# A change to a kernel

A Trainium2 kernel in raw Bass. Each change is traced through the code before it is run; then its result is given, and at the end why.

## The inputs

From the reference program:

~~~python
D_MODEL = 1024
BATCH = 1
SEQ = 128
DEPTH = 1
DEC_BATCH = 1
DEC_SEQ = 512
PAST_LEN = 256
GRID_W = 64
D_MIX = D_MODEL
D_LRU = D_MIX // 2
LRU_BLOCKS = 8
LRU_BW = D_LRU // LRU_BLOCKS
LRU_C = 8.0
CONV_W = 4
CONV_LEFT = 2
D_HGRN = D_MIX - D_LRU
HG_HEADS = 4
HG_DK = D_HGRN // HG_HEADS
HG_DV = D_HGRN // HG_HEADS
CHUNK = 16
N_EXPERTS = 16
EC_CAPACITY_FACTOR = 2
D_EXPERT = D_MODEL
N_MOD = 6
IN_SIZES = (D_LRU, D_LRU, D_HGRN, D_HGRN, D_HGRN, D_HGRN, D_HGRN)
D_IN = sum(IN_SIZES)
EPS = 1e-6
kernel_name = "hybrid_rglru_hgrn2_ec_moe_diffusion_step"
_drawn_inputs = setup_inputs
def setup_inputs(seed: int = 0) -> dict:
    key = jax.random.key(seed)
    ks = jax.random.split(key, 32)
    f32 = jnp.float32
    nrm = lambda k, shape, s: jax.random.normal(k, shape, f32) * s
    u = jax.random.uniform(ks[14], (DEPTH, 2, D_LRU), f32, minval=0.9, maxval=0.999)
    a0 = u ** (1.0 / LRU_C)
    return {
        "x_prompt": nrm(ks[0], (BATCH, SEQ, D_MODEL), 1.0),
        "x_sample": nrm(ks[1], (DEC_BATCH, DEC_SEQ, D_MODEL), 1.0),
        "state_lru": nrm(ks[2], (DEC_BATCH, DEPTH, 2, D_LRU), 0.5),
        "state_hgrn": nrm(ks[3], (DEC_BATCH, DEPTH, 2, HG_HEADS, HG_DK, HG_DV), 0.5),
        "c": nrm(ks[4], (DEC_BATCH, D_MODEL), 1.0),
        "c_ctx": nrm(ks[5], (D_MODEL,), 1.0),
        "w_ada": nrm(ks[6], (DEPTH, D_MODEL, N_MOD * D_MODEL), 0.5 * D_MODEL ** -0.5),
        "b_ada": nrm(ks[7], (DEPTH, N_MOD * D_MODEL), 0.01),
        "norm_mix": 1.0 + nrm(ks[8], (DEPTH, D_MODEL), 0.02),
        "w_in": nrm(ks[9], (DEPTH, D_MODEL, D_IN), D_MODEL ** -0.5),
        "conv_w": nrm(ks[10], (DEPTH, CONV_W, D_LRU), CONV_W ** -0.5),
        "conv_b": nrm(ks[11], (DEPTH, D_LRU), 0.01),
        "lru_wa": nrm(ks[12], (DEPTH, 2, LRU_BLOCKS, LRU_BW, LRU_BW), LRU_BW ** -0.5),
        "lru_ba": nrm(ks[13], (DEPTH, 2, D_LRU), 0.01),
        "lru_wx": nrm(ks[15], (DEPTH, 2, LRU_BLOCKS, LRU_BW, LRU_BW), LRU_BW ** -0.5),
        "lru_bx": nrm(ks[16], (DEPTH, 2, D_LRU), 0.01),
        "lru_lambda": jnp.log(a0) - jnp.log1p(-a0),
        "norm_lru": 1.0 + nrm(ks[17], (DEPTH, D_LRU), 0.02),
        "hgrn_gamma": nrm(ks[18], (2, DEPTH + 1, D_HGRN), 0.5),
        "norm_hgrn": 1.0 + nrm(ks[19], (DEPTH, HG_DV), 0.02),
        "w_out": nrm(ks[20], (DEPTH, D_MIX, D_MODEL), D_MIX ** -0.5),
        "norm_ffn": 1.0 + nrm(ks[21], (DEPTH, D_MODEL), 0.02),
        "w_router": nrm(ks[22], (DEPTH, D_MODEL, N_EXPERTS), D_MODEL ** -0.5),
        "w_gate": nrm(ks[23], (DEPTH, N_EXPERTS, D_MODEL, D_EXPERT), D_MODEL ** -0.5),
        "w_up": nrm(ks[24], (DEPTH, N_EXPERTS, D_MODEL, D_EXPERT), D_MODEL ** -0.5),
        "w_down": nrm(ks[25], (DEPTH, N_EXPERTS, D_EXPERT, D_MODEL), D_EXPERT ** -0.5),
        "norm_final": 1.0 + nrm(ks[26], (D_MODEL,), 0.02),
    }
def setup_inputs(seed=0):
    import zlib
    import numpy as np
    out = dict(_drawn_inputs(seed))
    spreads = {}
    factors = {'state_lru': 4.627,
     'state_hgrn': 8.0,
     'norm_mix': 3.513,
     'lru_ba': 8.0,
     'lru_bx': 8.0,
     'norm_lru': 8.0,
     'norm_hgrn': 8.0,
     'norm_ffn': 7.726,
     'norm_final': 2.785}
    for name, (base, spread) in spreads.items():
        noise = np.random.default_rng([zlib.crc32(name.encode()), seed]).standard_normal(out[name].shape)
        drawn = base * np.exp(spread * noise) if base else spread * noise
        out[name] = __import__('jax').numpy.asarray(drawn.astype(out[name].dtype))
    for name, factor in factors.items():
        out[name] = (out[name] * factor).astype(out[name].dtype)
    return out
~~~

## The kernel

This version passes the check below. Parts that the changes do not touch are left out, as marked.

~~~python
import numpy as np
import concourse.bass as bass
from concourse import mybir
from contextlib import ExitStack
F32 = mybir.dt.float32
I32 = mybir.dt.int32
U32 = mybir.dt.uint32
ALU = mybir.AluOpType
ACT = mybir.ActivationFunctionType
AX = mybir.AxisListType
P = 128
D = 1024
KT = D // P
TS, TP = 512, 128
T = TS + TP
NT = T // P
# ... lines 17 to 22 left out
NE = 16
CS, CP = 2 * TS // NE, 2 * TP // NE
CE = CS + CP
PAIRS = NE // 2
EPS = 1e-6
SLOTS = 6
# ... lines 29 to 44 left out
SLOT_OF, TURNS = {}, [0] * SLOTS
for _what, _slot in LOADS:
    SLOT_OF[_what] = (_slot, TURNS[_slot])
# ... lines 48 to 58 left out
USE = {item: n for n, item in enumerate(HEAD0 + [item for fill in FILL for item in fill])}
N_USE = len(USE)
UNITS = 2 * HEADS
ADA_UNIT = {0: 4, 1: 6, 3: 8, 5: 10}
Y_ORDER = [4, 5, 6, 0, 1, 2, 3, 7]
def program(nc, x_prompt, x_sample, state_lru, state_hgrn, c, c_ctx, w_ada, b_ada, norm_mix, w_in,
            conv_w, conv_b, lru_wa, lru_ba, lru_wx, lru_bx, lru_lambda, norm_lru, hgrn_gamma,
            norm_hgrn, w_out, norm_ffn, w_router, w_gate, w_up, w_down, norm_final,
# ... lines 67 to 73 stand in the diff
        def sb(name, shape, dt=F32):
            return ctx.enter_context(nc.sbuf_tensor(name, shape, dt))
        def sem(name):
            return ctx.enter_context(nc.semaphore(name))
# ... lines 78 to 81 left out
        reg_c = sb("reg_c", [P, 6400])
        reg_d = sb("reg_d", [P, 5120])
        reg_e = sb("reg_e", [P, 2048])
        o_sum = sb("o_sum", [P, T])
        state_out = sb("state_out", [P, P])
        ident = sb("ident", [P, P])
        causal = sb("causal", [P, P], I32)
        ones = sb("ones", [P, P])
        pv = sb("pv", [P, N_PARAM])
# ... lines 91 to 98 stand in the diff
        cs = sb("cs", [P, KT, 2])
        sp = sb("sp", [P, 6, 8])
        lb = sb("lb", [P, 8])
# ... lines 102 to 105 left out
        decay = sb("decay", [P, NT])
        stat = sb("stat", [P, 4, NT])
        w_rt = sb("w_rt", [P, KT, NE])
# ... lines 109 to 120 stand in the diff
        x_tok = reg_c[:, 0:NT * D].rearrange("p (i d) -> p i d", i=NT)
        yT_rows = reg_b[:, :].rearrange("p (i d) -> p i d", i=NT)
        prow = reg_d[:, 0:2 * P]
# ... lines 124 to 137 left out
        raw = [[reg_d[:, s * 2560 + m * T:s * 2560 + (m + 1) * T] for m in range(4)] for s in range(2)]
        scT = reg_e[:, 0:T]
# ... lines 140 to 157 stand in the diff
        hid_p = reg_b[:, 2304:2304 + 512]
        hsT = reg_b[:, 2816:2816 + D].rearrange("p (k n) -> p k n", k=KT)
        hpT = reg_b[:, 3840:3840 + 512].rearrange("p (m q) -> p m q", m=4)
        xg_s = reg_c[:, 0:D]
# ... lines 162 to 172 stand in the diff
                a = 512 + 256 * turned + P * (at % 2)
                return p67[:, a:a + P]
            a = P + 512 * turned + P * (at % 2)
            return p45[:, a:a + P]
        s_par, s_wbd, s_consts = sem("params_loaded"), sem("gate_weights_loaded"), sem("consts_made")
# ... lines 178 to 180 left out
        freed = [sem(f"ring_freed{s}") for s in range(SLOTS)]
# ... lines 182 to 184 left out
        ada_ps, ada_add, mods_done = sem("mods_turned"), sem("mods_added"), sem("mods_done")
        rows_ps, rows_cp, rows_st = sem("mod_rows_turned"), sem("mod_rows_ready"), sem("mod_rows_stored")
# ... lines 187 to 190 left out
        full = sem("pa_full")
        empty = [sem("pa0_empty"), sem("pa1_empty")]
# ... lines 193 to 207 left out
        o_ps, o_done = sem("outputs_ps"), sem("outputs_added")
        st_dma = sem("state_stored")
# ... lines 210 to 224 stand in the diff
        out_done, out_free = sem("out_rows_done"), sem("out_rows_free")
        added = [[sem(f"sample_rows_added{e}"), sem(f"prompt_rows_added{e}")] for e in range(2)]
# ... lines 227 to 234 left out
        def cols(name, a=0, b=None):
            n = ROWS_OF[name] if b is None else b
            return pv[:, ROW0[name] + a:ROW0[name] + n]
# ... lines 238 to 253 left out
        def _(sp_eng):
            for i in range(NT):
                src = x_sample[0, i * P:(i + 1) * P, :] if i < NT - 1 else x_prompt[0]
# ... lines 257 to 282 left out
        def _(pool):
# ... lines 284 to 295 left out
            for g, w in enumerate((lru_wa, lru_wx)):
                for d in range(2):
                    for hf in range(2):
                        src = w[0, d].rearrange("(j h) p e -> h p j e", h=2)[hf]
# ... lines 300 to 304 left out
            for u in range(2 * HEADS):
# ... lines 306 to 314 left out
                if u == UNITS - 1:
                    pool.wait_ge(rows_cp, 1)
                    pool.dma_start(mod_rows.rearrange("r (k q) -> (r k) q", q=P), row_turn[:, :]).then_inc(rows_st, 16)
            pool.wait_ge(s_done, 2 * HEADS)
# ... lines 319 to 344 stand in the diff
                        pool.wait_ge(out_done, 3 * i + 5)
# ... lines 346 to 349 left out
                    pool.indirect_dma_start(sum_rows, bass.IndirectOffsetOnAxis(at_s, 0), out_s[CS * e:CS * (e + 1), :], None,
                                            compute_op=ALU.add).then_inc(added[e][0], 16)
                    if e == 0:
                        pool.wait_ge(out_done, 3 * i + 6)
                    pool.indirect_dma_start(sum_rows, bass.IndirectOffsetOnAxis(at_p, 0), out_p[32 * e:32 * e + CP, :], None,
                                            compute_op=ALU.add).then_inc(added[e][1], 16)
# ... lines 356 to 362 left out
        def _(pe):
            def mm(out, lhsT, rhs, start=True, stop=True, **kw):
                return nc.tensor.matmul(out, lhsT, rhs, start=start, stop=stop, **kw)
            def wait_load(what):
                s, turn = SLOT_OF[what]
                pe.wait_ge(loaded[s], 16 * (turn + 1))
                return s
            def wait_pa(n):
                if n < 2:
                    pe.wait_ge(xr_in, n + 1)
                else:
                    pe.wait_ge(empty[n % 2], n // 2)
# ... lines 375 to 494 left out
            def scores(u):
# ... lines 496 to 502 left out
                if u in ADA_UNIT:
# ... lines 504 to 509 stand in the diff
                    dst, at = p45[:, 512 * (n % 2):512 * (n % 2) + P], n * P
                    mm(dst, W[4][:, at:at + P], W[3][:, at:at + P])
# ... lines 512 to 516 left out
            def outputs(u):
                pe.wait_ge(s0_in[u % 2], 16 * (u // 2 + 1))
                pe.wait_ge(s_done, u + 1)
                for n in range(NT):
                    a = n * P
                    pe.wait_ge(sc_done, NT * u + n + 1)
                    r = mm(p67[:, a:a + P], v_tok[:, a:a + P], scT[:, a:a + P], True, n == NT - 1)
                    if n < NT - 1:
# ... lines 525 to 541 stand in the diff
            nc.tensor.transpose(p67[:, P:P + N_MODT], prow[0:N_MODT, P:2 * P], ident[0:N_MODT, 0:N_MODT]).then_inc(pe_cols, 1)
# ... lines 543 to 568 left out
            for u in range(UNITS):
# ... lines 570 to 580 left out
                turn_v(u)
# ... lines 582 to 589 stand in the diff
                    ada_sum(ADA_UNIT[u] + 1)
# ... lines 591 to 596 left out
                if u in ADA_UNIT:
# ... lines 598 to 699 stand in the diff
                            w = wide[:, chunk(m, kh, q * SW // CS)[0], k4, cols]
                            r = mm(dst[rows, cols], xT[:, k, rows], w, k == 0, k == KT - 1)
                    return r
                def prompt_sums(m, kh, xT, dst):
                    for k4 in range(4):
                        k = 4 * kh + k4
                        for q in range(4):
                            half, e = q // 2, q % 2
# ... lines 708 to 710 left out
                            if k4 == 3 and half == 1:
                                r.then_inc(freed[s], 1)
                def rows_p(k, e):
                    return xpT[:, k, e, :]
                def hidden_p(k, e):
                    at = 64 * (k // 4) + 32 * e
                    return hpT[:, k % 4, at:at + CP]
                def turn_sample(half):
# ... lines 719 to 728 stand in the diff
                sample_sums("g", 1, 1, xsT, pa[0]).then_inc(g_ps, 1)
                prompt_sums("g", 1, rows_p, p45[:, 0:512])
# ... lines 731 to 736 left out
                sample_sums("u", 1, 0, xsT, pa[1]).then_inc(u_ps2, 1)
                sample_sums("u", 1, 1, xsT, pa[1]).then_inc(u_ps2, 1)
# ... lines 739 to 760 left out
        def _(act):
            steps = [0]
            def chain(ins):
                steps[0] += 1
                ins.then_inc(act_step, 1)
                act.wait_ge(act_step, steps[0])
            def A(out, in_, f, **kw):
                return nc.scalar.activation(out, in_, f, **kw)
# ... lines 769 to 887 left out
            for u in range(UNITS):
# ... lines 889 to 940 left out
                A(k_tok, p67[:, 0:512], ACT.Copy).then_inc(kt_done, 1)
# ... lines 942 to 944 left out
            act.dma_start(acc[:, 0:NT - 1, :], x_sample[0].rearrange("(i p) d -> p i d", p=P)).then_inc(s_xre, 16)
            act.dma_start(acc[:, NT - 1, :], x_prompt[0]).then_inc(s_xre, 16)
# ... lines 947 to 976 stand in the diff
                    cols_ = slice(half * 512, half * 512 + 512)
                    A(hid_s[:, cols_], pa[0][:, cols_], ACT.Silu).then_inc(silu_done, 1)
                s, turn = chunk("g", 1, 1)
                act.wait_ge(freed[s], i * 2 + turn + 1)
                A(hid_p, p45[:, 0:512], ACT.Silu).then_inc(silu_done, 1)
                for half in range(2):
                    act.wait_ge(ht2_ps, i * 3 + half + 1)
                    A(hsT[:, 4 * half:4 * half + 4, :].rearrange("p k n -> p (k n)"),
                      p67[:, half * 512:half * 512 + 512], ACT.Copy).then_inc(ht2_done, 1)
# ... lines 986 to 995 left out
        def _(dve):
            steps = [0]
            def chain(ins):
                steps[0] += 1
                ins.then_inc(dve_step, 1)
                dve.wait_ge(dve_step, steps[0])
# ... lines 1002 to 1147 left out
            for u in range(UNITS):
# ... lines 1149 to 1177 left out
                weigh(W[5], q, QSCALE)
                if d == 0 and h >= 1:
# ... lines 1180 to 1186 stand in the diff
                        dve.wait_ge(empty[m % 2], m // 2 + 1)
# ... lines 1188 to 1197 left out
                V.tensor_copy(state_out[:, :], p67[:, 3 * P:4 * P]).then_inc(s_done, 1)
                if u in ADA_UNIT:
# ... lines 1200 to 1211 stand in the diff
                                      p45[:, 512 * (n % 2):512 * (n % 2) + P]).then_inc(sc_done, 1)
                dve.wait_ge(o_ps, u + 1)
                if d == 0:
                    V.tensor_copy(o_sum[:, :], p67[:, 0:T]).then_inc(o_done, 1)
                else:
                    dve.wait_ge(o_done, u)
# ... lines 1218 to 1293 stand in the diff
                    hv, cols_ = hid_s[:, half * 512:half * 512 + 512], slice(half * 512, half * 512 + 512)
                    V.tensor_tensor(hv, hv, pa[1][:, cols_], ALU.mult).then_inc(hid_done, 1)
                dve.wait_ge(silu_done, i * 3 + 3)
                s, turn = chunk("u", 1, 1)
                dve.wait_ge(freed[s], i * 2 + turn + 1)
# ... lines 1299 to 1304 stand in the diff
                    V.scalar_tensor_tensor(out_s[:, cols_], pa[1][:, cols_], slot_s[:, 1, bass.ds(i, 1)], g2r[0][:, cols_],
                                           ALU.mult, ALU.mult).then_inc(out_done, 1)
                s, turn = chunk("d", 1, 1)
                dve.wait_ge(freed[s], i * 2 + turn + 1)
                for q in range(4):
                    half, e = q // 2, q % 2
                    rs, cols_ = slice(32 * q, 32 * q + CP), slice(half * 512, half * 512 + 512)
# ... lines 1312 to 1342 left out
~~~

## The check

Each version is built for the chip and then run in the instruction-level simulator with its race detector on. The run must end, and the outputs must be finite and agree with the reference within bounds. A version can fail by a data race, a semaphore race, a deadlock, NaN or inf, wrong values, a read of memory that it has not written, or a refusal by the build. The simulator fills memory that was never written with NaN and refuses most reads of bytes that still belong to an earlier tile.

## Change 1, to the kernel above

~~~diff
--- before.py
+++ after.py
@@ -67,7 +67,7 @@
             y_prompt, y_sample, new_state_lru, new_state_hgrn):
     h_rows = nc.dram_tensor("h_rows", [T, D], F32).ap()
     sum_rows = nc.dram_tensor("sum_rows", [T, D], F32).ap()
-    mod_rows = nc.dram_tensor("mod_rows", [8, D], F32).ap()
+    mod_rows = nc.dram_tensor("mod_rows", [4, D], F32).ap()
     ctx = ExitStack()
     with ctx:
         ctx.enter_context(nc.allow_non_contiguous_dma(reason="small per-head and per-block tiles"))
@@ -91,8 +91,13 @@
         bv = sb("bv", [P, N_MODT])
         mods = sb("mods", [P, N_MODT, 2])
         mix_scale = sb("mix_scale", [P, KT, 2])
-        row_cols = sb("row_cols", [P, 4, 2, KT])
-        row_turn = sb("row_turn", [64, P])
+        row_cols = sb("row_cols", [P, 2, 2, KT])
+        row_turn = sb("row_turn", [32, P])
+        ffn_scale = sb("ffn_scale", [P, KT, 2])
+        w_rs = sb("w_rs", [P, 2, KT, NE])
+        rt_bias = sb("rt_bias", [P, 2, NE])
+        ss_h = sb("ss_h", [P, 2, NT])
+        z_rt = sb("z_rt", [P, 2, NE])
         ada_sb = sb("ada_sb", [P, 2 * P])
         eps = sb("eps", [P, 1])
         hn = sb("hn", [P, T])
@@ -109,12 +114,14 @@
         sm = sb("sm", [P, 2, 4])
         aff = sb("aff", [P, 2, NE])
         slot_s = sb("slot_s", [P, 2, 8])
-        slot_p = sb("slot_p", [32, 8])
         slot_q = sb("slot_q", [P, 8])
-        slot_b = sb("slot_b", [CS, 16])
         row_s = sb("row_s", [P, PAIRS + 1], I32)
         row_p = sb("row_p", [32, PAIRS + 1], I32)
         row_b = sb("row_b", [CS, 16], I32)
+        def ps(name):
+            return ctx.enter_context(nc.psum_tensor(name, [P, 1024], F32))
+        pa = [ps("pa0"), ps("pa1")]
+        p45, p67 = ps("p45"), ps("p67")
         hT = reg_a[:, :].rearrange("p (k t) -> p k t", k=KT)
         acc = reg_a[:, :].rearrange("p (i d) -> p i d", i=NT)
         yT = reg_b[:, :].rearrange("p (k t) -> p k t", k=KT)
@@ -140,18 +147,23 @@
         v_tok = reg_e[:, T:2 * T]
         s0 = [reg_e[:, 1280 + b * P:1280 + (b + 1) * P] for b in range(2)]
         s123 = [reg_e[:, 1536 + b * P:1536 + (b + 1) * P] for b in range(3)]
-        rowv = {(j, g): reg_c[:, (2 * n + g) * D:(2 * n + g + 1) * D]
-                for n, j in ((2, 2), (0, 4), (1, 3)) for g in range(2)}
+        g1r = [reg_c[:, (4 + g) * D:(5 + g) * D] for g in range(2)]
+        g2r = g1r
+        y_tmp = reg_c[:, 2 * D:3 * D]
+        dump = reg_c[:, 3 * D:4 * D]
         h_tok = [reg_d[:, b * D:(b + 1) * D] for b in range(2)]
-        h2T = [reg_d[:, (2 + b) * D:(3 + b) * D] for b in range(2)]
+        accT = [reg_d[:, (2 + b) * D:(3 + b) * D] for b in range(2)]
         nf_row = reg_d[:, 4 * D:5 * D]
         affT = reg_e[0:NE, 0:T]
-        val_s = reg_e[0:NE, 640:704]
-        idx_s = reg_e[0:NE, 704:768].bitcast(U32)
-        idxf_s = reg_e[0:NE, 768:832]
-        val_p = reg_e[0:NE, 832:880]
-        idx_p = reg_e[0:NE, 880:896].bitcast(U32)
-        idxf_p = reg_e[0:NE, 896:944]
+        val_h = [reg_e[0:NE, 640 + 64 * b:704 + 64 * b] for b in range(2)]
+        idx_h = [reg_e[0:NE, 768 + 64 * b:832 + 64 * b].bitcast(U32) for b in range(2)]
+        idf_h = [reg_e[0:NE, 896 + 64 * b:960 + 64 * b] for b in range(2)]
+        first = reg_e[0:NE, 1024:1088].bitcast(I32)
+        val_s = reg_e[0:NE, 1088:1152]
+        val_p = reg_e[0:NE, 1152:1168]
+        idx_p = reg_e[0:NE, 1168:1184].bitcast(U32)
+        idf_p = reg_e[0:NE, 1184:1232]
+        slots_in_s, slots_in_p = pa[1][:, 0:512], pa[1][:, 512:1024]
         xsT = reg_b[:, 0:KT * P].rearrange("p (k n) -> p k n", k=KT)
         xpT = reg_b[:, 1024:1024 + KT * 32].rearrange("p (k e n) -> p k e n", k=KT, e=2)
         hid_s = reg_b[:, 1280:1280 + D]
@@ -162,11 +174,6 @@
         xg_p = reg_c[0:32, D:2 * D]
         out_s = reg_c[:, 2 * D:3 * D]
         out_p = reg_c[:, 3 * D:4 * D]
-        g2r = [reg_c[:, (4 + g) * D:(5 + g) * D] for g in range(2)]
-        def ps(name):
-            return ctx.enter_context(nc.psum_tensor(name, [P, 1024], F32))
-        pa = [ps("pa0"), ps("pa1")]
-        p45, p67 = ps("p45"), ps("p67")
         four = [pa[0], pa[1], p45, p67]
         def ada_at(at, turned):
             if at < 4:
@@ -210,15 +217,19 @@
         hsq, hn_ps, hlog, hstd, hy = sem("head_squares"), sem("head_norm_sums"), sem("head_norm_log"), sem("head_norm_rstd"), sem("head_y_done")
         lst_ps, lst_done = sem("lru_state_turned"), sem("lru_state_row")
         s_xre, rows_in_s, g2_in = sem("x_reloaded"), sem("rows_loaded"), sem("g2_rows_loaded")
-        wo_ps, acc_done, ss2, h_sc, h_std, h_ready = sem("y_ps"), sem("residual_done"), sem("ffn_squares"), sem("ffn_var"), sem("ffn_std"), sem("h_ready")
+        y_ps, y_free = sem("y_sums"), sem("y_taken")
+        acc_done, ss2, h_sc, h_std = sem("residual_done"), sem("ffn_squares"), sem("ffn_var"), sem("ffn_std")
+        h_ready = sem("ffn_rstd")
         h_store = [sem("h_stored0"), sem("h_stored1")]
         ht_ps, ht_done, lg_ps, mx_done, ex_done, aff_done, at_ps, at_done = (sem(x) for x in (
             "h_turned", "hT_ready", "logits_ps", "max_done", "exp_done", "aff_done", "aff_turned", "affT_ready"))
-        topk_done, slots_ps, slots_done = sem("topk_done"), sem("slots_ps"), sem("slots_done")
+        wrs_done, rb_ps, rb_done = sem("router_scaled"), sem("router_bias_sums"), sem("router_bias")
+        topk_s, topk_p, pads_done = sem("sample_topk_done"), sem("prompt_topk_done"), sem("row_pads_done")
+        slots_ps, rows_s_done, rows_p_done = sem("slots_ps"), sem("sample_slots_done"), sem("prompt_slots_done")
         nf_in = sem("norm_final_loaded")
         acc_store = sem("residual_stored")
-        g_s, g_p, xg_used = sem("sample_rows_gathered"), sem("prompt_rows_gathered"), sem("gathered_rows_used")
-        xs_ps, xs_done = sem("xs_turned"), sem("xs_ready")
+        g_s, g_p = sem("sample_rows_gathered"), sem("prompt_rows_gathered")
+        xs_ps, xs_done, xp_ps, xp_done = sem("xs_turned"), sem("xs_ready"), sem("xp_turned"), sem("xp_ready")
         g_ps, u_ps2, d_ps = sem("gate_sample_sums"), sem("up_sample_sums"), sem("down_sample_sums")
         silu_done, hid_done = sem("silu_done"), sem("hidden_done")
         ht2_ps, ht2_done = sem("hidden_turned"), sem("hiddenT_ready")
@@ -319,26 +330,31 @@
             pool.dma_start(new_state_hgrn[0, 0, 1, HEADS - 1], state_out[:, :]).then_inc(st_dma, 16)
             pool.wait_ge(o_ps, UNITS)
             pool.wait_ge(rows_st, 16)
-            for n, j in ((0, 2), (1, 4), (2, 3)):
-                for g in range(2):
-                    pool.dma_start(rowv[(j, g)], mod_rows[2 * n + g].partition_broadcast(P)).then_inc(rows_in_s, 16)
+            for g in range(2):
+                pool.dma_start(g1r[g], mod_rows[g].partition_broadcast(P)).then_inc(rows_in_s, 16)
             pool.wait_ge(hy, HEADS)
             pool.dma_start(nf_row, norm_final.partition_broadcast(P)).then_inc(nf_in, 16)
-            pool.wait_ge(acc_done, NT)
+            def gather_s(i):
+                pool.indirect_dma_start(xg_s, None, h_rows[0:TS, :], bass.IndirectOffsetOnAxis(row_s[:, i:i + 1], 0)).then_inc(g_s, 16)
+            def gather_p(i):
+                pool.indirect_dma_start(xg_p, None, h_rows, bass.IndirectOffsetOnAxis(row_p[:, i:i + 1], 0)).then_inc(g_p, 16)
+            pool.wait_ge(rows_s_done, 1)
+            pool.wait_ge(h_store[0], 16 * 2)
+            pool.wait_ge(h_store[1], 16 * 2)
+            gather_s(0)
+            pool.wait_ge(rows_p_done, 1)
+            pool.wait_ge(h_store[0], 16 * 3)
+            gather_p(0)
+            pool.wait_ge(y_free, 2 * NT)
             for g in range(2):
-                pool.dma_start(g2r[g], mod_rows[6 + g].partition_broadcast(P)).then_inc(g2_in, 16)
-            pool.wait_ge(slots_done, 1)
-            pool.wait_ge(h_store[0], 16 * 3)
-            pool.wait_ge(h_store[1], 16 * 2)
-            def gather(i):
-                pool.indirect_dma_start(xg_s, None, h_rows, bass.IndirectOffsetOnAxis(row_s[:, i:i + 1], 0)).then_inc(g_s, 16)
-                pool.indirect_dma_start(xg_p, None, h_rows, bass.IndirectOffsetOnAxis(row_p[:, i:i + 1], 0)).then_inc(g_p, 16)
-            gather(0)
+                pool.dma_start(g2r[g], mod_rows[2 + g].partition_broadcast(P)).then_inc(g2_in, 16)
             pool.sem_inc(out_free, 1)
             pool.wait_ge(acc_store, 16 * NT)
             for i in range(PAIRS):
-                pool.wait_ge(xg_used, i + 1)
-                gather(i + 1)
+                pool.wait_ge(xs_ps, i + 1)
+                gather_s(i + 1)
+                pool.wait_ge(xp_ps, i + 1)
+                gather_p(i + 1)
                 for e in range(2):
                     if e == 0:
                         at_s, at_p = row_s[0:CS, i:i + 1], row_p[0:CP, i:i + 1]
@@ -504,6 +520,7 @@
                     pe.wait_ge(ada_add, ADA_UNIT[u] + 2)
                 if u == 6:
                     pe.wait_ge(rows_cp, 1)
+                    pe.wait_ge(rb_done, 1)
                 for n in range(NT):
                     if n >= 2:
                         pe.wait_ge(sc_done, NT * u + n - 1)
@@ -525,17 +542,22 @@
                         st = s0[u % 2] if n == 0 else s123[n - 1]
                         mm(p67[:, a:a + P], st, W[5][:, a:a + P], False, True)
                 r.then_inc(o_ps, 1)
-            def y_sums(i, half, ks):
+            def y_sums(i, a, b):
                 m = N_USE + i
-                s = wait_load(("out", half))
-                for k in ks:
+                for n in range(a, b):
+                    half, at = n // KT, n % KT
+                    s = SLOT_OF[("out", half)][0]
+                    if at == 0:
+                        wait_load(("out", half))
+                        if i < 2:
+                            wait_pa(m)
+                        else:
+                            pe.wait_ge(y_free, 2 * (i - 2) + half + 1)
+                    k = Y_ORDER[at]
                     r = mm(pa[m % 2][:, half * 512:half * 512 + 512], yT[:, k, i * P:(i + 1) * P], ring[:, s, k, :],
-                           k == Y_ORDER[0], k == Y_ORDER[-1])
-                if ks[-1] == Y_ORDER[-1]:
-                    if half == 1:
-                        r.then_inc(full, 1)
-                    elif i == NT - 1:
-                        r.then_inc(freed[s], 1)
+                           at == 0, at == KT - 1)
+                    if at == KT - 1:
+                        r.then_inc(y_ps, 1)
             pe.wait_ge(s_consts, 3)
             pe.wait_ge(s_par, 16 * (len(ROWS_OF) + 1))
             nc.tensor.transpose(p67[:, 0:N_PARAM], prow[0:N_PARAM, 0:P], ident[0:N_PARAM, 0:N_PARAM])
@@ -582,8 +604,13 @@
                 if u == 6:
                     pe.wait_ge(mods_done, 3)
                     pe.wait_ge(hlog, u // 2)
-                    nc.tensor.transpose(p45[0:64, 896:1024], row_cols[:, :, :, :].rearrange("p n g k -> p (n g k)"),
+                    nc.tensor.transpose(p45[0:32, 896:1024], row_cols[:, :, :, :].rearrange("p n g k -> p (n g k)"),
                                         ident[:, :]).then_inc(rows_ps, 1)
+                    for g in range(2):
+                        for k in range(KT):
+                            r = mm(p45[:, 768 + NE * g:768 + NE * (g + 1)], mods[:, 3 * KT + k, g:g + 1].to_broadcast([P, P]),
+                                   w_rt[:, k, :], k == 0, k == KT - 1)
+                    r.then_inc(rb_ps, 1)
                 for item in fill[1:-1]:
                     project(item)
                 if u in ADA_UNIT and u % 2:
@@ -598,102 +625,104 @@
                     ada_turn(ADA_UNIT[u])
                 scores(u)
                 outputs(u)
-            wait_pa(N_USE)
             pe.wait_ge(gr_y, LT)
-            y_sums(0, 0, Y_ORDER[:-1])
+            y_sums(0, 0, KT - 1)
             head_norm(HEADS - 1)
-            y_sums(0, 1, Y_ORDER[:-1])
-            wait_pa(N_USE + 1)
-            y_sums(1, 0, Y_ORDER[:-1])
-            y_sums(1, 1, Y_ORDER[:-1])
+            y_sums(0, KT, 2 * KT - 1)
+            y_sums(1, 0, KT - 1)
+            y_sums(1, KT, 2 * KT - 1)
             pe.wait_ge(hy, HEADS)
             for i in range(2):
-                y_sums(i, 0, Y_ORDER[-1:])
-                y_sums(i, 1, Y_ORDER[-1:])
-            def h_turn(i):
-                pe.wait_ge(h_ready, i + 1)
+                y_sums(i, KT - 1, KT)
+                y_sums(i, 2 * KT - 1, 2 * KT)
+            def acc_turn(i):
+                pe.wait_ge(acc_done, 2 * i + 2)
                 if i == 0:
                     pe.wait_ge(hlog, HEADS)
                 else:
                     pe.wait_ge(ht_done, i)
                 for k in range(KT):
-                    r = nc.tensor.transpose(p45[:, k * P:(k + 1) * P], h_tok[i % 2][:, k * P:(k + 1) * P], ident[:, :])
+                    r = nc.tensor.transpose(p45[:, k * P:(k + 1) * P], acc[:, i, k * P:(k + 1) * P], ident[:, :])
                 r.then_inc(ht_ps, 1)
             def logits(i):
+                g = int(i == NT - 1)
                 pe.wait_ge(ht_done, i + 1)
                 if i == 0:
                     pe.wait_ge(o_done, UNITS)
+                    pe.wait_ge(wrs_done, 1)
                 else:
-                    pe.wait_ge(aff_done, i)
+                    pe.wait_ge(mx_done, i)
                 for k in range(KT):
-                    r = mm(p67[:, 0:NE], h2T[i % 2][:, k * P:(k + 1) * P], w_rt[:, k, :], k == 0, k == KT - 1)
+                    r = mm(p67[:, 0:NE], accT[i % 2][:, k * P:(k + 1) * P], w_rs[:, g, k, :], k == 0, k == KT - 1)
                 r.then_inc(lg_ps, 1)
             def aff_turn(i):
                 pe.wait_ge(aff_done, i + 1)
                 if i >= 1:
                     pe.wait_ge(at_done, i)
                 nc.tensor.transpose(p67[0:NE, 512:512 + P], aff[:, i % 2, :], ident[:, :]).then_inc(at_ps, 1)
-            wait_pa(N_USE + 2)
-            y_sums(2, 0, Y_ORDER)
-            y_sums(2, 1, Y_ORDER)
-            h_turn(0)
-            wait_pa(N_USE + 3)
-            y_sums(3, 0, Y_ORDER)
+            y_sums(2, 0, 4)
+            acc_turn(0)
+            y_sums(2, 4, 8)
             logits(0)
-            h_turn(1)
-            y_sums(3, 1, Y_ORDER)
+            acc_turn(1)
+            y_sums(2, 8, 12)
             aff_turn(0)
             logits(1)
-            h_turn(2)
-            wait_pa(N_USE + 4)
-            y_sums(4, 0, Y_ORDER)
+            y_sums(2, 12, 16)
             aff_turn(1)
+            y_sums(3, 0, 2)
+            acc_turn(2)
+            y_sums(3, 2, 6)
             logits(2)
-            h_turn(3)
-            y_sums(4, 1, Y_ORDER)
-            pe.wait_ge(full, N_USE + NT)
-            pe.sem_inc(freed[SLOT_OF[("out", 1)][0]], 1)
+            y_sums(3, 6, 10)
             aff_turn(2)
+            y_sums(3, 10, 16)
+            y_sums(4, 0, 2)
+            acc_turn(3)
+            y_sums(4, 2, 4)
             logits(3)
-            h_turn(4)
+            y_sums(4, 4, 6)
             aff_turn(3)
+            y_sums(4, 6, 16)
+            for half in range(2):
+                pe.wait_ge(y_ps, 2 * NT)
+                pe.sem_inc(freed[SLOT_OF[("out", half)][0]], 1)
+            pe.wait_ge(topk_s, 1)
+            pe.wait_ge(y_free, 2 * (NT - 1))
+            for m, src in enumerate((idf_h[1], val_s)):
+                for odd in range(2):
+                    mm(slots_in_s[64 * odd:64 * odd + 64, 8 * m:8 * m + 8], src, ident[0:NE, odd:NE:2])
+            mm(slots_in_s[0:CS, 16:24], idf_h[1], ident[0:NE, 1:NE:2]).then_inc(slots_ps, 1)
+            acc_turn(4)
             logits(4)
             aff_turn(4)
-            pe.wait_ge(topk_done, 1)
-            for m, src in enumerate((idxf_s, val_s)):
-                for odd in range(2):
-                    mm(p45[64 * odd:64 * odd + 64, 8 * m:8 * m + 8], src, ident[0:NE, odd:NE:2])
-            mm(p45[0:32, 16:24], idxf_p[:, 16:48], ident[0:NE, 0:NE:2], True, False)
-            mm(p45[0:32, 16:24], idxf_p[:, 0:32], ident[0:NE, 1:NE:2], False, True)
-            mm(p45[0:CS, 24:32], idxf_s, ident[0:NE, 1:NE:2])
-            mm(p45[0:CP, 32:40], idxf_p[:, 16:32], ident[0:NE, 1:NE:2])
+            pe.wait_ge(topk_p, 1)
+            mm(slots_in_p[0:32, 0:8], idf_p[:, 16:48], ident[0:NE, 0:NE:2], True, False)
+            mm(slots_in_p[0:32, 0:8], idf_p[:, 0:32], ident[0:NE, 1:NE:2], False, True)
+            mm(slots_in_p[0:CP, 8:16], idf_p[:, 16:32], ident[0:NE, 1:NE:2])
             for q in range(4):
-                r = mm(p45[32 * q:32 * q + CP, 40:48], val_p[:, 16:32], ident[0:NE, q % 2:NE:2])
+                r = mm(slots_in_p[32 * q:32 * q + CP, 16:24], val_p, ident[0:NE, q % 2:NE:2])
             r.then_inc(slots_ps, 1)
             def turn_rows(i):
                 pe.wait_ge(g_s, 16 * (i + 1))
-                pe.wait_ge(g_p, 16 * (i + 1))
                 for k in range(KT):
                     r = nc.tensor.transpose(p67[:, k * P:(k + 1) * P], xg_s[:, k * P:(k + 1) * P], ident[:, :])
                 r.then_inc(xs_ps, 1)
+            def turn_prompt_rows(i):
                 for k in range(KT):
-                    r = nc.tensor.transpose(pa[0][:, 512 + k * 32:512 + (k + 1) * 32], xg_p[:, k * P:(k + 1) * P],
-                                            ident[0:32, 0:32])
-                r.then_inc(xs_ps, 1)
-                pe.wait_ge(xs_ps, i * 2 + 2)
-                pe.sem_inc(xg_used, 1)
-            pe.wait_ge(empty[(N_USE + NT - 1) % 2], (N_USE + NT - 1) // 2 + 1)
+                    r = nc.tensor.transpose(p67[:, k * 32:(k + 1) * 32], xg_p[:, k * P:(k + 1) * P], ident[0:32, 0:32])
+                r.then_inc(xp_ps, 1)
             pe.wait_ge(at_done, NT)
             turn_rows(0)
-            pe.wait_ge(slots_done, 1)
+            pe.wait_ge(y_free, 2 * NT)
             with pe.Fori(0, PAIRS) as i:
                 def use(m, kh):
                     for e in range(2):
                         s, turn = chunk(m, kh, e)
                         pe.wait_ge(loaded[s], i * 32 + 16 * (turn + 1))
-                def sample_sums(m, kh, half, xT, dst):
+                def sample_sums(m, kh, half, xT, dst, steps=(0, 1, 2, 3)):
                     cols = slice(half * 512, half * 512 + 512)
-                    for k4 in range(4):
+                    for k4 in steps:
                         k = 4 * kh + k4
                         for q in range(P // SW):
                             rows = slice(q * SW, (q + 1) * SW)
@@ -719,10 +748,14 @@
                     for f in range(4 * half, 4 * half + 4):
                         r = nc.tensor.transpose(p67[:, f * P:(f + 1) * P], hid_s[:, f * P:(f + 1) * P], ident[:, :])
                     r.then_inc(ht2_ps, 1)
-                pe.wait_ge(xs_done, i * 2 + 2)
+                pe.wait_ge(xs_done, i + 1)
                 use("g", 0)
                 sample_sums("g", 0, 0, xsT, pa[0])
-                sample_sums("g", 0, 1, xsT, pa[0])
+                pe.wait_ge(g_p, i * 16 + 16)
+                sample_sums("g", 0, 1, xsT, pa[0], (0,))
+                turn_prompt_rows(i)
+                sample_sums("g", 0, 1, xsT, pa[0], (1, 2, 3))
+                pe.wait_ge(xp_done, i + 1)
                 prompt_sums("g", 0, rows_p, p45[:, 0:512])
                 use("g", 1)
                 sample_sums("g", 1, 0, xsT, pa[0]).then_inc(g_ps, 1)
@@ -947,30 +980,26 @@
             head_square(HEADS - 1)
             head_log(HEADS - 1)
             head_rstd(HEADS - 1)
-            def squares(i):
-                act.wait_ge(acc_done, i + 1)
+            for i in range(NT):
+                for half in range(2):
+                    act.wait_ge(acc_done, 2 * i + half + 1)
+                    r = A(dump[:, half * 512:half * 512 + 512], acc[:, i, half * 512:half * 512 + 512], ACT.Square, accum_out=ss_h[:, half, i:i + 1])
+                r.then_inc(ss2, 1)
                 act.dma_start(sum_rows[i * P:(i + 1) * P, :], acc[:, i, :]).then_inc(acc_store, 16)
-                A(h_tok[i % 2], acc[:, i, :], ACT.Square, accum_out=stat[:, 0, i:i + 1]).then_inc(ss2, 1)
                 act.wait_ge(h_sc, i + 1)
-                A(stat[:, 2, i:i + 1], stat[:, 1, i:i + 1], ACT.Sqrt).then_inc(h_std, 1)
-            def turn_out(i):
-                act.wait_ge(h_ready, i + 1)
-                dst = h_rows[i * P:(i + 1) * P, :]
-                act.dma_start(dst, h_tok[i % 2]).then_inc(h_store[i % 2], 16)
+                A(stat[:, 2, i:i + 1], stat[:, 1, i:i + 1], ACT.Sqrt, bias=eps[:, 0:1], scale=1.0 / D).then_inc(h_std, 1)
                 act.wait_ge(ht_ps, i + 1)
                 if i >= 2:
                     act.wait_ge(lg_ps, i - 1)
-                A(h2T[i % 2], p45[:, :], ACT.Copy).then_inc(ht_done, 1)
-            def softmax_exp(i):
+                A(accT[i % 2], p45[:, :], ACT.Copy).then_inc(ht_done, 1)
                 act.wait_ge(mx_done, i + 1)
-                A(aff[:, i % 2, :], p67[:, 0:NE], ACT.Exp, bias=sm[:, i % 2, 0:1],
+                A(aff[:, i % 2, :], z_rt[:, i % 2, :], ACT.Exp, bias=sm[:, i % 2, 0:1],
                   accum_out=sm[:, i % 2, 1:2]).then_inc(ex_done, 1)
-            squares(0)
-            for i in range(NT):
-                turn_out(i)
-                if i + 1 < NT:
-                    squares(i + 1)
-                softmax_exp(i)
+                act.wait_ge(h_ready, i + 1)
+                if i >= 2:
+                    act.wait_ge(h_store[i % 2], 16 * (i // 2))
+                chain(A(h_tok[i % 2], acc[:, i, :], ACT.Identity, scale=stat[:, 3, i:i + 1]))
+                act.dma_start(h_rows[i * P:(i + 1) * P, :], h_tok[i % 2]).then_inc(h_store[i % 2], 16)
             with act.Fori(0, PAIRS) as i:
                 for half in range(2):
                     act.wait_ge(g_ps, i * 2 + half + 1)
@@ -1180,7 +1209,9 @@
                     head_out(h - 1)
                 if u == 6:
                     dve.wait_ge(rows_ps, 1)
-                    V.tensor_copy(row_turn[:, :], p45[0:64, 896:1024]).then_inc(rows_cp, 1)
+                    dve.wait_ge(rb_ps, 1)
+                    V.tensor_copy(row_turn[:, :], p45[0:32, 896:1024]).then_inc(rows_cp, 1)
+                    V.tensor_copy(rt_bias[:, :, :].rearrange("p g e -> p (g e)"), p45[:, 768:768 + 2 * NE]).then_inc(rb_done, 1)
                 if u == UNITS - 1:
                     for j in range(LT):
                         m = USE[(IN_GR, j)]
@@ -1200,12 +1231,16 @@
                     ada_bias(ADA_UNIT[u])
                 if u == 5:
                     dve.wait_ge(ada_add, 12)
-                    for n, j in ((0, 2), (2, 3), (3, 5)):
+                    for n, j in ((0, 2), (1, 5)):
                         V.tensor_copy(row_cols[:, n, :, :].rearrange("p g k -> p k g"), mods[:, j * KT:(j + 1) * KT, :])
-                    scale = row_cols[:, 1, :, :].rearrange("p g k -> p k g")
-                    chain(V.tensor_scalar(scale, mods[:, 4 * KT:5 * KT, :], 1.0, None, ALU.add))
-                    V.tensor_tensor(scale, scale, cols("norm_ffn").unsqueeze(2).to_broadcast([P, KT, 2]),
+                    chain(V.tensor_scalar(ffn_scale[:, :, :], mods[:, 4 * KT:5 * KT, :], 1.0, None, ALU.add))
+                    V.tensor_tensor(ffn_scale[:, :, :], ffn_scale[:, :, :], cols("norm_ffn").unsqueeze(2).to_broadcast([P, KT, 2]),
                                     ALU.mult).then_inc(mods_done, 1)
+                    dve.wait_ge(mods_done, 3)
+                    dve.wait_ge(s_wbd, 16 * 9)
+                    for g in range(2):
+                        r = V.tensor_tensor(w_rs[:, g, :, :], w_rt[:, :, :], ffn_scale[:, :, g:g + 1].to_broadcast([P, KT, NE]), ALU.mult)
+                    r.then_inc(wrs_done, 1)
                 for n in range(NT):
                     dve.wait_ge(sc_ps, NT * u + n + 1)
                     V.copy_predicated(scT[:, n * P:(n + 1) * P], causal[:, :],
@@ -1218,76 +1253,115 @@
                     V.tensor_tensor(o_sum[:, 0:TS], o_sum[:, 0:TS], p67[:, 0:TS][:, ::-1], ALU.add)
                     V.tensor_tensor(o_sum[:, TS:T], o_sum[:, TS:T], p67[:, TS:T][:, ::-1], ALU.add).then_inc(o_done, 1)
             head_out(HEADS - 1)
-            def residual(i):
-                m, g = N_USE + i, int(i == NT - 1)
-                dve.wait_ge(full, m + 1)
-                if i == 0:
-                    dve.wait_ge(rows_in_s, 16 * 6)
+            def residual(i, half):
+                m, g, cols_ = N_USE + i, int(i == NT - 1), slice(half * 512, half * 512 + 512)
+                dve.wait_ge(y_ps, 2 * i + half + 1)
+                if i == 0 and half == 0:
+                    dve.wait_ge(rows_in_s, 16 * 2)
                     dve.wait_ge(s_xre, 32)
-                if i >= 2:
-                    dve.wait_ge(h_store[i % 2], 16 * (i // 2))
-                    dve.wait_ge(ht_ps, i - 1)
-                V.tensor_tensor(h_tok[i % 2], pa[m % 2][:, :], rowv[(2, g)], ALU.mult).then_inc(empty[m % 2], 1)
-                dve.wait_ge(empty[m % 2], m // 2 + 1)
-                V.tensor_tensor(acc[:, i, :], acc[:, i, :], h_tok[i % 2], ALU.add).then_inc(acc_done, 1)
+                V.tensor_tensor(y_tmp[:, cols_], pa[m % 2][:, cols_], g1r[g][:, cols_], ALU.mult).then_inc(y_free, 1)
+                dve.wait_ge(y_free, 2 * i + half + 1)
+                V.tensor_tensor(acc[:, i, cols_], acc[:, i, cols_], y_tmp[:, cols_], ALU.add).then_inc(acc_done, 1)
+            def norm_sum(i):
                 dve.wait_ge(ss2, i + 1)
-                V.tensor_scalar(stat[:, 1, i:i + 1], stat[:, 0, i:i + 1], 1.0 / D, EPS, ALU.mult, ALU.add).then_inc(h_sc, 1)
+                V.tensor_tensor(stat[:, 1, i:i + 1], ss_h[:, 0, i:i + 1], ss_h[:, 1, i:i + 1], ALU.add).then_inc(h_sc, 1)
+            def norm_rstd(i):
                 dve.wait_ge(h_std, i + 1)
-                chain(V.reciprocal(stat[:, 3, i:i + 1], stat[:, 2, i:i + 1]))
-                chain(V.scalar_tensor_tensor(h_tok[i % 2], acc[:, i, :], stat[:, 3, i:i + 1], rowv[(4, g)], ALU.mult, ALU.mult))
-                V.tensor_tensor(h_tok[i % 2], h_tok[i % 2], rowv[(3, g)], ALU.add).then_inc(h_ready, 1)
+                V.reciprocal(stat[:, 3, i:i + 1], stat[:, 2, i:i + 1]).then_inc(h_ready, 1)
             def softmax(i):
+                g = int(i == NT - 1)
                 dve.wait_ge(lg_ps, i + 1)
-                if i >= 2:
-                    dve.wait_ge(at_ps, i - 1)
-                chain(V.reduce_max(sm[:, i % 2, 2:3], p67[:, 0:NE], AX.X))
+                dve.wait_ge(h_ready, i + 1)
+                chain(V.scalar_tensor_tensor(z_rt[:, i % 2, :], p67[:, 0:NE], stat[:, 3, i:i + 1], rt_bias[:, g, :], ALU.mult, ALU.add))
+                chain(V.reduce_max(sm[:, i % 2, 2:3], z_rt[:, i % 2, :], AX.X))
                 V.tensor_scalar(sm[:, i % 2, 0:1], sm[:, i % 2, 2:3], -1.0, None, ALU.mult).then_inc(mx_done, 1)
                 dve.wait_ge(ex_done, i + 1)
                 chain(V.reciprocal(sm[:, i % 2, 3:4], sm[:, i % 2, 1:2]))
+                if i >= 2:
+                    dve.wait_ge(at_ps, i - 1)
                 V.tensor_scalar(aff[:, i % 2, :], aff[:, i % 2, :], sm[:, i % 2, 3:4], None, ALU.mult).then_inc(aff_done, 1)
+            def turned(i):
                 dve.wait_ge(at_ps, i + 1)
                 V.tensor_copy(affT[:, i * P:(i + 1) * P], p67[0:NE, 512:512 + P]).then_inc(at_done, 1)
-            residual(0)
-            for i in range(NT):
-                if i + 1 < NT:
-                    residual(i + 1)
-                softmax(i)
-            dve.wait_ge(at_done, NT)
-            for g in range(4):
-                V.memset((val_p[:, 0:16], val_p[:, 32:48], idxf_p[:, 0:16], idxf_p[:, 32:48])[g], 0.0)
-            for a, b, val, idx, vo, count in ((0, TS, val_s, idx_s, 0, CS), (TS, T, val_p, idx_p, 16, CP)):
-                row = affT[:, a:b]
-                for n in range(0, count, 8):
-                    v8 = val[:, vo + n:vo + n + 8]
+                dve.wait_ge(at_done, i + 1)
+            def best(row, val, idx, a, b):
+                for n in range(a, b, 8):
+                    v8 = val[:, n:n + 8]
                     chain(V.max(v8, row))
                     chain(V.max_index(idx[:, n:n + 8], v8, row))
                     chain(V.match_replace(row, v8, row, -1.0))
-            chain(V.tensor_copy(idxf_s, idx_s))
-            chain(V.tensor_copy(idxf_p[:, 16:32], idx_p))
-            V.tensor_scalar(idxf_p[:, 16:32], idxf_p[:, 16:32], float(TS), None, ALU.add).then_inc(topk_done, 1)
-            chain(V.memset(row_s[:, :], 0))
-            chain(V.memset(row_p[:, :], 0))
-            chain(V.memset(slot_q[:, :], 0.0))
+            half_row = [affT[:, 256 * b:256 * b + 256] for b in range(2)]
+            for i in range(2):
+                for half in range(2):
+                    residual(i, half)
+            norm_sum(0)
+            norm_rstd(0)
+            softmax(0)
+            norm_sum(1)
+            norm_rstd(1)
+            turned(0)
+            softmax(1)
+            residual(2, 0)
+            for g in range(2):
+                V.memset((idf_p[:, 0:16], idf_p[:, 32:48])[g], 0.0)
+            V.memset(row_s[:, :], 0)
+            V.memset(row_p[:, :], 0).then_inc(pads_done, 1)
+            turned(1)
+            residual(2, 1)
+            best(half_row[0], val_h[0], idx_h[0], 0, 16)
+            norm_sum(2)
+            norm_rstd(2)
+            best(half_row[0], val_h[0], idx_h[0], 16, 40)
+            softmax(2)
+            best(half_row[0], val_h[0], idx_h[0], 40, 56)
+            turned(2)
+            residual(3, 0)
+            best(half_row[0], val_h[0], idx_h[0], 56, 64)
+            chain(V.tensor_copy(idf_h[0], idx_h[0]))
+            residual(3, 1)
+            norm_sum(3)
+            norm_rstd(3)
+            softmax(3)
+            turned(3)
+            best(half_row[1], val_h[1], idx_h[1], 0, CS)
+            back_idx, back_val = idx_h[1][:, ::-1], val_h[1][:, ::-1]
+            chain(V.tensor_copy(idf_h[1], back_idx))
+            chain(V.tensor_scalar(idf_h[1], idf_h[1], float(TS // 2), None, ALU.add))
+            chain(V.tensor_tensor(first, val_h[0], back_val, ALU.is_ge))
+            chain(V.tensor_tensor(val_s, val_h[0], back_val, ALU.max))
+            V.copy_predicated(idf_h[1], first, idf_h[0]).then_inc(topk_s, 1)
+            residual(4, 0)
+            residual(4, 1)
+            dve.wait_ge(pads_done, 1)
             dve.wait_ge(slots_ps, 1)
-            chain(V.tensor_copy(slot_s[:, :, :].rearrange("p a b -> p (a b)"), p45[:, 0:16]))
-            chain(V.tensor_copy(slot_p[:, :], p45[0:32, 16:24]))
-            chain(V.tensor_copy(slot_b[:, 0:8], p45[0:CS, 24:32]))
-            chain(V.memset(slot_b[:, 8:16], 0.0))
-            chain(V.tensor_copy(slot_b[0:CP, 8:16], p45[0:CP, 32:40]))
-            for q in range(4):
-                chain(V.tensor_copy(slot_q[32 * q:32 * q + CP, :], p45[32 * q:32 * q + CP, 40:48]))
-            chain(V.tensor_copy(row_s[:, 0:PAIRS], slot_s[:, 0, :]))
-            chain(V.tensor_copy(row_b[:, :], slot_b[:, :]))
-            V.tensor_copy(row_p[:, 0:PAIRS], slot_p[:, :]).then_inc(slots_done, 1)
-            dve.wait_ge(g2_in, 32)
+            V.tensor_copy(row_s[:, 0:PAIRS], slots_in_s[:, 0:8]).then_inc(rows_s_done, 1)
+            V.tensor_copy(row_b[:, 0:8], slots_in_s[0:CS, 16:24])
+            V.tensor_copy(slot_s[:, :, :].rearrange("p a b -> p (a b)"), slots_in_s[:, 0:16])
+            norm_sum(4)
+            norm_rstd(4)
+            softmax(4)
+            turned(4)
+            best(affT[:, TS:T], val_p, idx_p, 0, CP)
+            chain(V.tensor_copy(idf_p[:, 16:32], idx_p))
+            V.tensor_scalar(idf_p[:, 16:32], idf_p[:, 16:32], float(TS), None, ALU.add).then_inc(topk_p, 1)
+            dve.wait_ge(slots_ps, 2)
+            V.tensor_copy(row_p[:, 0:PAIRS], slots_in_p[0:32, 0:8]).then_inc(rows_p_done, 1)
+            V.tensor_copy(row_b[0:CP, 8:16], slots_in_p[0:CP, 8:16])
+            chain(V.tensor_copy(slot_q[:, :], slots_in_p[:, 16:24]))
             dve.sem_inc(out_done, 3)
             def rows_in(count):
-                dve.wait_ge(xs_ps, count * 2 + 1)
-                V.tensor_copy(xsT.rearrange("p k n -> p (k n)"), p67[:, :]).then_inc(xs_done, 1)
-                dve.wait_ge(xs_ps, count * 2 + 2)
-                V.tensor_copy(xpT.rearrange("p k e n -> p (k e n)"), pa[0][:, 512:768]).then_inc(xs_done, 1)
+                dve.wait_ge(xs_ps, count + 1)
+                for k in range(KT):
+                    r = V.tensor_scalar(xsT[:, k, :], p67[:, k * P:(k + 1) * P], ffn_scale[:, k, 0:1], mods[:, 3 * KT + k, 0:1],
+                                        ALU.mult, ALU.add)
+                r.then_inc(xs_done, 1)
             rows_in(0)
             with dve.Fori(0, PAIRS) as i:
+                dve.wait_ge(xp_ps, i + 1)
+                for k in range(KT):
+                    r = V.tensor_scalar(xpT[:, k, :, :].rearrange("p e n -> p (e n)"), p67[:, k * 32:(k + 1) * 32],
+                                        ffn_scale[:, k, 1:2], mods[:, 3 * KT + k, 1:2], ALU.mult, ALU.add)
+                r.then_inc(xp_done, 1)
                 for half in range(2):
                     dve.wait_ge(silu_done, i * 3 + half + 1)
                     dve.wait_ge(u_ps2, i * 2 + half + 1)
@@ -1299,6 +1373,7 @@
                 V.tensor_tensor(hid_p, hid_p, p45[:, 512:1024], ALU.mult).then_inc(hid_done, 1)
                 rows_in(i + 1)
                 dve.wait_ge(out_free, i + 1)
+                dve.wait_ge(g2_in, 32)
                 for half in range(2):
                     dve.wait_ge(d_ps, i * 2 + half + 1)
                     cols_ = slice(half * 512, half * 512 + 512)
~~~

### Trace

1. Hunks in order.
- `mod_rows` 8 to 4 rows; `row_cols` [P,2,2,KT], `row_turn` [32,P].
- New SBUF: `ffn_scale`, `w_rs`, `rt_bias`, `ss_h`, `z_rt`. `slot_p`, `slot_b` go.
- PSUM allocations move earlier. Views: `g1r`/`g2r` share reg_c 4D:6D, `y_tmp` 2D:3D, `dump` 3D:4D, `accT` reg_d 2D:4D, top-k views in reg_e 640:1232, `slots_in_s/p` in the two banks of pa[1].
- Semaphores: `y_ps`, `y_free`, `wrs_done`, `rb_ps`, `rb_done`, `topk_s/p`, `pads_done`, `rows_s/p_done`, `xp_ps/done`.
- Pool: gathers split, g2 load after `y_free` 10.
- PE: bias sums at u == 6, `y_sums` by steps, `acc_turn`, new interleave, slots in pa[1], prompt rows turned in p67.
- ACT: one loop per token tile. DVE: scaled router weights, half-tile residuals, two-half top-k, scale and shift on gathered columns.

2. Do the mod rows still line up? `row_cols` n=0 is j=2 and n=1 is j=5. Flattened (n g k) it has 2·2·8 = 32 columns, turned into 32 rows and stored as "(r k) q" with r = 2n+g. `mod_rows[g]` is gate 1 and `mod_rows[2 + g]` is gate 2. They match.

3. Is the u == 6 bias area free? p45 768:800 shares bank 1 with 896:1024 and with the turned ada area 640:896. `ADA_UNIT` ends with unit 5, and DVE waits `ada_add` 12 before `mods_done` 3, for which PE waits. The transpose and both sum groups are sequential, so no open group loses its bits. DVE waits both `rows_ps` and `rb_ps` before it reads the bank, and `scores(6)` waits `rb_done`. The stationary operand `mods[...].to_broadcast([P, P])` gives each output row the same shift@w, as `rt_bias` needs. PE's own wait for `w_rt` lies in left-out lines; the old logits depended on it as well, later in the program. It remains a small unknown.

4. Algebra: logits = rstd·(acc @ (w·scale)) + shift@w. `w_rs` is w_rt times `ffn_scale`, written after a wait on `mods_done` 3 and `s_wbd` 144. Softmax uses `stat[:, 3, i]` per token and `rt_bias[:, g]`. `h_rows` now holds acc·rstd; scale and shift enter per feature in `rows_in` with g=0 and in the prompt form with g=1, where the feature is the partition. The square root takes scale 1/D and bias eps over the sum of both halves. The values agree.

5. `y_sums` counts: increments go (0,0),(0,1),(1,0),(1,1), and so on, so DVE's `2*i + half + 1` fits. Tile 2 half 0 needs `y_free` 1, half 1 needs 2; tile 4 needs 5 and 6. Each half is one bank of pa[m % 2], and the reader of tile i-2 is exactly that increment. Transposes placed inside an open y group go to p45 or p67, never to pa.

6. Deadlock? Walk: DVE residuals 0 and 1 need y_ps 1..4, available. PE gets `y_free` 1, starts tile 2, `acc_turn(0)`, then logits(0) after ACT's `ht_done` 1, which needs `h_sc` 1 from `norm_sum(0)`. softmax(0) gives `mx_done`, ACT gives `ex_done`. turned(0) needs aff_turn(0), which stands before logits(1). Middle: residual(3,0) needs y_ps 7, reached at n=7 in `y_sums(3, 6, 10)`, ahead of aff_turn(2)'s successors. logits(3) needs `mx_done` 3, and `acc_turn(3)` needs `acc_done` 8, after PE finished tile 3. Last: PE waits `topk_s` after all y sums; DVE reaches it with turned(3), then residual(4), then waits `slots_ps` 1. PE sends that before acc_turn(4). No cycle.

7. The aff guard moved: `at_ps >= i - 1` now follows ACT's Exp. Can Exp(2) overwrite `aff[:, 0]` while aff_turn(0) reads it? DVE runs turned(0), which waits `at_ps` 1, before softmax(2) raises `mx_done` 3. Likewise turned(1) and turned(2) come before softmax 3 and 4. The program order carries what the old wait did. For `z_rt`, softmax(i-2)'s `ex_done` wait covers reuse.

8. Top-k: each half gives 64 descending values. max(A[i], B[63-i]) is the union's top 64, and `copy_predicated` picks matching indices with 256 added to B's. Chunks 0-16, 16-40, 40-56, 56-64 are complete. half_row[0] starts after turned(1), half_row[1] after turned(3). reg_e ranges are disjoint: `first` ends 1088, val_s 1152, val_p 1168, idx_p 1184, idf_p 1232.

9. Slots in pa[1]: PE waits `y_free` 8, so tiles 0 to 3 are taken, but tile 4 lives in pa[(N_USE + 4) % 2]. With N_USE even this is pa[0]; odd would destroy tile 4 before residual(4). The lists that give N_USE are left out. Six projections of four tiles make 24, which is even, though that is inference.
`slot_q[:, :]` copies all 128 partitions while only 32q..32q+15 are new. With N_USE even, the rest are finite tile 3 sums, and the consumer slices `32 * q:32 * q + CP`. `row_b[0:CP, 8:16]` covers the CP prompt rows that scatters take; the e == 1 lines are not shown.

10. Does Pool see finished indices? row_s is padded before `pads_done`, then `rows_s_done` fires on its copy. gather_s(0) waits both stores at 32, covering tiles 0 to 3; gather_p waits store 0 at 48. row_b is written before the chained slot_q copy and `dve.sem_inc(out_done, 3)`, for which the scatters wait. The g2 load overwrites g1r only after `y_free` 10, the last reader.

11. ACT stores: tiles 2, 3, 4 wait 16, 16, 32 before rewriting h_tok, and the Identity is chained before its DMA. That respects the Trainium skill's DMA page: only the full increment shows that the transfer is done. `dump` becomes out_p after DVE has waited `ss2` 5.

12. Pair loop: at trip 0 PE waits `xs_done` 1, then `g_p` 16, and turns prompt rows into p67 0:256, whose sample rows DVE has taken. `sample_sums` around it stays open in pa[0], another bank. DVE reads p67 after `xp_ps`, PE waits `xp_done` before the prompt sums, and hidden transposes come later. Trip 7: gather_s(8) and gather_p(8) read the zero column 8; turn_rows(8) gets g_s 144. Nothing printed now waits for g_p 144. Its target reg_c[0:32, D:2D] would race only if the left-out tail reuses it; this stays open.

13. Space grows by about 1.2 KiB and the full total cannot be formed. PSUM remains four 4 KiB tensors.

14. Weighing: no printed line yields a fault. Among the unclosed points are PE's wait for `w_rt`, the parity of N_USE, the last gather_p and small rounding in the expert choice. The riskiest new access is Exp writing `aff[:, i % 2, :]`, closed by `dve.wait_ge(at_ps, i + 1)` in `turned`. The forecast is a pass.

Verdict before the run: it passes the check (chance of passing: 80 in 100).

### Result

The version passed the check. It also gave the right result on a Trainium2 chip.

## Why change 1 passed

A near version failed with a data race:

~~~text
PsumBankConflict: PSUM bank conflict (core 0): DVE READ(p45) and the earlier PE WRITE(p45) both use PSUM bank 5, partitions 0-31, and nothing orders them: the earlier instruction is PE instruction #1279 and engine DVE is only synchronized with PE instructions through #1263.
Prior Instruction I-2009 :  PE Matmult out=[dt.float32@p45_set+784:[[1024, 128], [1, 16]]] in=[dt.float32@w_rt_set+112:[[128, 128], [1, 16]], dt.float32@mods_set+63:[[96, 128], [0, 128]]] start_tensor_calc=False stop_tensor_calc=True tile_size=(128, 128) tile_position=(0, 0)  update:S[router_bias_sums]++1
[cut]
~~~

From that version to this one (the hunks that bear on the fault; 6 others are left out):

~~~diff
--- before.py
+++ after.py
@@ -1209,6 +1210,6 @@
                 if u == 6:
                     dve.wait_ge(rows_ps, 1)
+                    dve.wait_ge(rb_ps, 1)
                     V.tensor_copy(row_turn[:, :], p45[0:32, 896:1024]).then_inc(rows_cp, 1)
-                    dve.wait_ge(rb_ps, 1)
                     V.tensor_copy(rt_bias[:, :, :].rearrange("p g e -> p (g e)"), p45[:, 768:768 + 2 * NE]).then_inc(rb_done, 1)
                 if u == UNITS - 1:
~~~

The easiest place to break is p45's second bank at u == 6. PE transposes into `p45[0:32, 896:1024]` and signals `rows_ps`. It then issues 2·8 = 16 bias matmuls into columns 768:800 of the same bank and signals `rb_ps`. DVE reads both areas on partitions that include 0-31.

In the near version DVE waited only `rows_ps` before the `row_turn` copy; `dve.wait_ge(rb_ps, 1)` came after it. The message says DVE was synchronized only through PE #1263, while #1279 wrote p45+784, which is `768 + NE * g` at g = 1, and updates router_bias_sums. The gap of 16 fits the transpose followed by the 16 matmuls. The DVE instruction is cut from the message; `row_turn` is the likely reader, since its copy covers exactly partitions 0-31 and stands before the missing wait.

Both waits now precede both copies. On the other side, `scores(6)` waits `rows_cp` and `rb_done` before PE continues there.

The deciding rule is that two engines must be ordered per bank and 32-partition quadrant even when their columns are disjoint. The message shows the check, and the Trainium skill's PSUM page states the rule for hardware. The near version on a chip: not run.

The trace in hindsight. Step 3 decided it: it saw that the bias columns and 896:1024 share a bank, and that "DVE waits both `rows_ps` and `rb_ps` before it reads the bank".

In step 13 the tensor sizes themselves grow by 1384 − 224 = 1160 bytes.

Step 3's doubt about `w_rt` narrows but does not close in print. DVE waits `s_wbd` 144 at u == 5 before that unit's `sc_done`, which PE's `outputs(5)` waits for; that 144 includes `w_rt` is likely.

Step 9 guessed the parity of N_USE from left-out lists. The correct result supports even, since odd would overwrite tile 4. Step 12's last `gather_p`, for which no printed line waits, remains in the passing version. No fault was reported, but the left-out tail still leaves it unproved.

To carry over. When new matmuls are placed in a PSUM bank and 32-partition quadrant that already hold a result for another engine, and PE does not first wait for that engine's reads, check that the reader's first access to that bank waits for the last of the new matmuls, not only for the one whose columns it reads.
